# A change to a kernel

A Trainium2 kernel in raw Bass. Each change is traced through the code before it is run; then its result is given, and at the end why.

## The inputs

From the reference program:

~~~python
D_MODEL = 1024
BATCH = 1
SEQ = 1024
DEPTH = 1
N_MIXERS = 2
N_HGRN_LAYERS = (DEPTH + N_MIXERS - 1) // N_MIXERS
N_ATTN_LAYERS = (DEPTH - 1 + N_MIXERS - 1) // N_MIXERS
HGRN_HEAD_DIM = 128
HGRN_HEADS = D_MODEL // HGRN_HEAD_DIM
HGRN_CHUNK = 64
ATTN_HEADS = 16
ATTN_HEAD_DIM = D_MODEL // ATTN_HEADS
DILATED_GROUPS = ((128, 1), (512, 4), (2048, 16))
N_GROUPS = len(DILATED_GROUPS)
ATTN_BLOCK = 128
MLP_HIDDEN = 4 * D_MODEL
NORM_EPS = 1e-6
MIX_WIDTH = D_MODEL
CONV_WIDTH = MIX_WIDTH // 2
CONV_GROUPS = 8
CONV_K = 3
RET_WIDTH = MIX_WIDTH - CONV_WIDTH
RET_HEADS = 4
RET_HEAD_DIM = RET_WIDTH // RET_HEADS
RET_CHUNK = 128
ROPE_BASE = 10000.0
D_FF = 4 * D_MODEL
IN_COLS = 3 * CONV_WIDTH + 4 * RET_WIDTH
_drawn_inputs = setup_inputs
def setup_inputs(seed=0):
    out = dict(first_inputs(seed))
    for name, value in second_inputs(seed + 1).items():
        if name != "x":
            out[name + "_2"] = value
    return out
def setup_inputs(seed=0):
    import zlib
    import numpy as np
    out = dict(_drawn_inputs(seed))
    spreads = {}
    factors = {'hgrn_out_norm': 3.254, 'ret_norm_g_2': 3.215, 'norm_mlp': 2.721, 'conv_norm_g_2': 2.883}
    for name, (base, spread) in spreads.items():
        noise = np.random.default_rng([zlib.crc32(name.encode()), seed]).standard_normal(out[name].shape)
        drawn = base * np.exp(spread * noise) if base else spread * noise
        out[name] = __import__('jax').numpy.asarray(drawn.astype(out[name].dtype))
    for name, factor in factors.items():
        out[name] = (out[name] * factor).astype(out[name].dtype)
    return out
~~~

## The kernel

This version passes the check below. Parts that the changes do not touch are left out, as marked.

~~~python
from contextlib import ExitStack
import numpy as np
import concourse.bass as bass
from concourse import mybir
ALU = mybir.AluOpType
ACT = mybir.ActivationFunctionType
F32 = mybir.dt.float32
F32R = mybir.dt.float32r
U8 = mybir.dt.uint8
P = 128
D = 1024
S = 1024
KT = D // P
HALF = 512
NH = S // HALF
BLK = 128
NB = S // BLK
# ... lines 18 to 70 left out
        first = T_HGRN if n == 1 else T_HGRN2 + len(HG_ORDER) * (n - 2)
# ... lines 72 to 74 left out
    at = RET_ORDER.index(name)
# ... lines 76 to 87 left out
    n, stride, first = step
# ... lines 89 to 94 left out
    n, stride, first = step
# ... lines 96 to 98 left out
def build(nc, stream, x_t, gains, conv_w, lower_bound, head_rows, head_scalars, rope, ident_in, ones_in, masks_in, x_park, op_park, out_t):
    with ExitStack() as ctx:
        cursor = [(nc.sbuf_base + 63) // 64 * 64]
        def place(name, shape, dtype=F32, at=None):
            size = int(np.prod(shape[1:])) * (1 if dtype == U8 else 4)
            if at is None:
                at = cursor[0]
                cursor[0] += (size + 31) // 32 * 32
            return nc.alloc_sbuf_tensor_at(name, shape, dtype, offset=at)
# ... lines 108 to 111 left out
        def sem(name):
            return ctx.enter_context(nc.semaphore(name))
        KB = 1024
        at_x, at_r0, at_r1 = room(32 * KB), room(88 * KB), room(64 * KB)
        x_res = place("x_res", [P, KT, S], at=at_x)
        x_in = place("x_in", [P, KT, S], at=at_x)
        hi = [place(f"operand{r}_hi", [P, KT, S], F32R, at=a) for r, a in enumerate((at_r0, at_r1))]
        lo = [place(f"operand{r}_lo", [P, KT, S], F32R, at=a + 32 * KB) for r, a in enumerate((at_r0, at_r1))]
# ... lines 120 to 126 left out
        sq_sum = place("sq_sum", [P, NH, HALF], at=at_sum)
        g_in = place("g_in", [P, NH, HALF], at=at_sum)
        conv_u = place("conv_u", [P, S + 2], at=at_sum)
        at_work = at_r0 + 64 * KB
        work = place("work", [P, 4, HALF], at=at_work)
# ... lines 132 to 135 left out
        sig = place("sig", [P, NH, HALF], at=at_sig)
        sq_sum_g = place("sq_sum_g", [P, NH, HALF], at=at_inv)
# ... lines 138 to 140 left out
        gain = place("gain", [P, 9, KT])
# ... lines 142 to 144 left out
        G_MIX1, G_MLP1, G_MIX2, G_MLP2, G_FINAL, G_OUT1, G_OUT2, G_END1, G_END1_MIX2 = range(9)
# ... lines 146 to 162 left out
        op_hi = [place(f"wino{n}_hi", [P, 2, HALF], F32R, at=at_r1 + n * 8 * KB) for n in range(7)]
        op_lo = [place(f"wino{n}_lo", [P, 2, HALF], F32R, at=at_r1 + n * 8 * KB + 4 * KB) for n in range(7)]
        op_raw = [place(f"wino{n}", [P, 2, HALF], at=at_r1 + n * 8 * KB + 4 * KB) for n in range(7)]
        stage = place("stage", [P, 4, HALF], at=at_r1 + 56 * KB)
# ... lines 167 to 173 left out
        at_xop = [at_r0 + n * KB for n in (0, 8, 32, 40, 64, 72, 80)]
        xop_hi = [place(f"xop{n}_hi", [P, 2, HALF], F32R, at=at_xop[n]) for n in range(7)]
        xop_lo = [place(f"xop{n}_lo", [P, 2, HALF], F32R, at=at_xop[n] + 4 * KB) for n in range(7)]
        xop_raw = [place(f"xop{n}", [P, 2, HALF], at=at_xop[n] + 4 * KB) for n in range(7)]
        y_hi, y_lo = [None] * 7, [None] * 7
        for op, m, half in ((B11, 4, 0), (T1, 4, 1), (B21, 6, 0), (B22, 6, 1)):
            y_hi[op] = hi[0][:, m:m + 2, half * HALF:(half + 1) * HALF]
            y_lo[op] = lo[0][:, m:m + 2, half * HALF:(half + 1) * HALF]
        swapped = [place(f"swapped{n}", [P, 2, 2, HALF], F32R, at=at_x + n * 8 * KB) for n in range(len(SWAPPED))]
        for n, op in enumerate(SWAPPED):
            y_hi[op], y_lo[op] = swapped[n][:, 0], swapped[n][:, 1]
        y_raw = [None] * 8
        for n, op in enumerate((B11, B12, B21, T1)):
            y_raw[op] = place(f"y_raw{n}", [P, 2, HALF], at=at_r1 + (32 + 4 * n) * KB)
        for n, op in enumerate(SWAPPED):
            y_raw[op] = place(f"swapped_raw{n}", [P, 2, HALF], at=at_x + n * 8 * KB + 4 * KB)
        x_sq = place("x_sq", [P, NH, HALF], at=at_xop[T4])
# ... lines 191 to 196 stand in the diff
        r_k_t = place("ret_k_t", [P, NB, P], at=a + 4 * KB)
        r_v = place("ret_v", [P, NB, P], at=a + 8 * KB)
        r_state = place("ret_state", [P, NB, P], at=a + 12 * KB)
        a = at_r1 + 32 * KB
# ... lines 201 to 209 left out
        prod_ps = ctx.enter_context(nc.psum_tensor("prod_ps", [P, 4, HALF], F32))
# ... lines 211 to 221 left out
        prod = sem("prod")
# ... lines 223 to 256 left out
        s_ready = sem("s_ready")
        u_ready = sem("u_ready")
        u_high = sem("u_high")
        sq_ready = sem("sq_ready")
        norm_sum = sem("norm_sum")
# ... lines 262 to 268 stand in the diff
        qk_ready = sem("qk_ready")
        level_mixed = sem("level_mixed")
        level_fed = sem("level_fed")
        rms_paired = sem("rms_paired")
        rms_widened = sem("rms_widened")
# ... lines 274 to 284 left out
        banks = [prod_ps[:, n] for n in range(4)] + [side_ps[:, 0, 0:HALF], side_ps[:, 0, HALF:S]]
# ... lines 286 to 291 left out
        def plain_h(m):
            return [plain_raw[:, m + n % 2, (n // 2) * HALF:(n // 2 + 1) * HALF] for n in range(4)]
        Y_ORDER = SWAPPED + (T1,)
        PLAIN_ORDER = [piece for m in range(0, KT, 2) for piece in ((m, 0), (m + 1, 1), (m, 1), (m + 1, 0))]
        H_ORDER = (B11, T1, T2, B21, B22, T3, T4)
        def square_home(m, half):
            if m < X_WINO:
                return x_sq[:, half]
            if m < KT - 1:
                return x_raw[:, m + 1, half * HALF:(half + 1) * HALF]
            return stage[:, 0] if half else last_sq[:]
        early_product = side_ps[:, 0, HALF:S]
# ... lines 304 to 311 left out
        def _(sp):
# ... lines 313 to 323 left out
            def load_x(half, k):
                tok = slice(half * HALF, (half + 1) * HALF)
# ... lines 326 to 348 left out
            def mlp(u_before, u0, index):
# ... lines 350 to 353 left out
                def fetch_behind(g, r, u, n):
                    if n < 2:
                        sp.wait_ge(up_prod, at(g, 14, 7 * (first_up + r) + (3, 5)[n]))
                    else:
                        sp.wait_ge(prod, at(g, 16, 2 * (u0 + u) + 4))
# ... lines 359 to 403 left out
            for k in range(KT):
# ... lines 405 to 407 left out
                sp.dma_start(x_res[:, k], x_t[k]).then_inc(x_again[k], 16)
# ... lines 409 to 411 left out
            for half in range(NH):
                for k in range(KT):
                    tok = slice(half * HALF, (half + 1) * HALF)
                    sp.wait_ge(final_tile, half * KT + k + 1)
                    sp.dma_start(out_t[k, :, tok], x_res[:, k, tok]).then_inc(stored, 16)
            sp.wait_ge(stored, 16 * NH * KT)
        @block.gpsimd
        def _(pool):
            def split_unit(u, slot, slot_free=None):
# ... lines 421 to 423 left out
                elif not (isinstance(u, int) and u < 2):
                    pool.wait_ge(prod, u * 2 - 2)
                pool.sem_inc(high_begun, 1)
# ... lines 427 to 433 left out
            def split_after_late_start(u, slot, seen):
# ... lines 435 to 441 left out
                pool.wait_ge(prod, u * 2 - 2)
# ... lines 443 to 450 left out
            def split_pair(u, slot, q):
# ... lines 452 to 464 left out
                pool.sem_inc(high_made, 1)
            def split_upper(u, r):
                pool.wait_ge(w_landed[1], u * 8 + 8)
                pool.wait_ge(prod, u * 2 - 2)
                pool.sem_inc(high_begun, 1)
# ... lines 470 to 481 left out
            def split_both(u, q):
# ... lines 483 to 499 left out
                for slot in range(2):
                    low(a22_lo[slot][:], w_raw[:, slot, 6:8], more_hi[slot][:, 4:6], 7 + slot).then_inc(w_split, 1)
                    pool.sem_inc(high_made, 1)
            def split_mlp(u0, index):
# ... lines 504 to 516 left out
                    group(g, q)
                group(groups - 1, q)
                for slot in range(2):
                    split_unit(down + slot, slot, (up_prod, 7 * ((index + 1) * UP_PAIRS - 1) + 4))
                if index:
# ... lines 522 to 548 stand in the diff
                    ks = slice(part * KT // 4, (part + 1) * KT // 4)
                    pool.wait_ge(first_landed[u][part], 16)
                    high = nc.gpsimd.tensor_copy(w_hi[:, u, ks], w_raw[:, u, ks])
                    if part < 3:
                        high.then_inc(first_high[u], 1)
# ... lines 554 to 571 left out
        def _(pe):
# ... lines 573 to 577 left out
            def tiles(slot, half, region, ks, count=None, into=None):
                into = prod_ps[:, 2 * slot + half] if into is None else into
                act = slice(half * HALF, (half + 1) * HALF)
                for k in ks:
                    if count is not None:
                        pe.wait_ge(*count(k, half))
                    w_h, w_l = w_hi[:, slot, k], w_lo[:, slot, k]
                    a_h, a_l = hi[region][:, k, act], lo[region][:, k, act]
                    nc.tensor.matmul(into, w_h, a_h, start=(k == 0), stop=False)
                    nc.tensor.matmul(into, w_h, a_l, start=False, stop=False)
                    last = nc.tensor.matmul(into, w_l, a_h, start=False, stop=(k == KT - 1))
                return last
            def product(u, slot, half, region, count=None, mid=None):
                begin(u, slot, half)
                tiles(slot, half, region, range(KT // 2), count)
                if mid is not None:
                    mid()
                tiles(slot, half, region, range(KT // 2, KT), count).then_inc(prod, 1)
            def by_tile_then_half(ready, before):
                return lambda k, half: (ready, before + (2 * k + half + 1))
            def late_start(u, region, count, after):
                for b in range(4):
                    begin(u + b // 2, b // 2, b % 2)
                    last = tiles(b // 2, b % 2, region, range(KT - 1), count)
# ... lines 602 to 605 left out
                for b in range(4):
                    tiles(b // 2, b % 2, region, [KT - 1], count).then_inc(prod, 1)
            def units(u0, pairs, region, first=0):
                with pe.Fori(first, pairs) as j:
                    for slot in range(2):
                        for half in range(NH):
                            product(j * 2 + (u0 + slot), slot, half, region)
# ... lines 613 to 654 left out
            def norm_sums(t, count, total=flat_sum, chunks=range(NB)):
                all_taken(t)
                pe.wait_ge(norm_sum, count)
# ... lines 658 to 753 left out
            tiles_as_split(0, x_count).then_inc(prod, 1)
            tiles_as_split(1, None)
            tiles(0, 1, 0, range(KT), x_count).then_inc(prod, 1)
            tiles(1, 1, 0, range(KT)).then_inc(prod, 2)
# ... lines 758 to 761 left out
            tiles(0, 0, 0, range(KT // 2, KT - 1), into=early_product)
            norm_spread(T_NORM0 + 1, 1)
            tiles(0, 0, 0, [KT - 1], into=early_product).then_inc(prod, 1)
# ... lines 765 to 782 left out
            def wino(into, slot, which, operand, first):
                for kk in range(2):
                    w_h, w_l = weight(slot, which, kk)
                    a_h, a_l = operand[0][:, kk], operand[1][:, kk]
                    nc.tensor.matmul(into, w_h, a_h, start=first and kk == 0, stop=False, skip_group_check=not first)
                    nc.tensor.matmul(into, w_h, a_l, start=False, stop=False, skip_group_check=not first)
                    mm = nc.tensor.matmul(into, w_l, a_h, start=False, stop=kk == 1, skip_group_check=not first)
# ... lines 790 to 793 left out
            def end_sums(half):
                t = T_NORM4 + 2 * half
                (pair_free if half else all_taken)(t)
                pe.wait_ge(norm_sum, 6 + half)
# ... lines 798 to 804 left out
            def last_down(u, h_count, order):
                def piece(n, ks, count=None):
                    m, half = order[n]
                    act = slice(half * HALF, (half + 1) * HALF)
                    into = prod_ps[:, 2 * (m % 2) + half]
                    for k in ks:
                        if count is not None:
                            pe.wait_ge(*count(k, half))
                        at_w = 4 * (m % 2) + k
                        w_h, w_l = w_hi[:, m // 2 % 2, at_w], w_lo[:, m // 2 % 2, at_w]
                        a_h, a_l = hi[1][:, k, act], lo[1][:, k, act]
                        nc.tensor.matmul(into, w_h, a_h, start=k == 0, stop=False)
                        nc.tensor.matmul(into, w_h, a_l, start=False, stop=False)
                        mm = nc.tensor.matmul(into, w_l, a_h, start=False, stop=k == WINO - 1)
                    return mm
# ... lines 820 to 822 left out
                def whole(n):
# ... lines 824 to 826 left out
                    pe.wait_ge(evac, 2 * u + ahead + 1)
                    piece(n, range(WINO)).then_inc(prod, 1)
                pe.wait_ge(w_split, u + 1)
                pe.wait_ge(evac, 2 * u - 4)
                for n in (0, 2, 3):
# ... lines 832 to 841 stand in the diff
                    for n in range(13, 16):
                        whole(n)
                    return
                end_sums(0)
                whole(13)
# ... lines 847 to 851 left out
            def mlp(u0, index, before, h_before, t_norm, count, roots):
# ... lines 853 to 872 left out
                def pairs(g):
                    for p in range(PAIRS):
# ... lines 875 to 905 left out
                        wino(bank_a[p % 2], slot, S3, h_op[T3], False).then_inc(prod, 2)
                def upper(into, i, half, first, start, mid=None):
                    act = slice(half * HALF, (half + 1) * HALF)
                    for kk in range(KT - X_WINO):
# ... lines 910 to 912 left out
                        if kk == 2 and mid is not None:
# ... lines 914 to 924 left out
                def first_up_pair(u, into, after_p3, after_p7):
# ... lines 926 to 950 left out
                    wino(b_u, 0, A22, x_op[T4], False).then_inc(prod, 2)
                    upper(b_v, 0, 1, False, True).then_inc(up_prod, 1)
                    upper(b_u, 1, 0, False, True).then_inc(prod, 2)
                def up_pair(g, r, q, u, into, both_split=True, new=False, behind_down=False, fetched=False, in_last=None):
                    b_u, b_v, b_w = into[:3]
                    u += u0
                    def half(bank, slot, which, op, first, part, y_wait=None):
# ... lines 958 to 962 left out
                        if slot and y_wait is not None:
                            if new:
                                pe.wait_ge(y_ready, 4 * index + (2, 1, 3, 4)[y_wait])
                            elif fetched and y_wait:
                                pe.wait_ge(op_back[y_wait - 1], at(g, 16, 16 * (first_group + 1)))
                        return wino(bank, slot, which, (x_op, y_op)[slot][op], first and slot == 0)
                    def both(*product, y_wait=None):
                        half(bank, 0, *product)
                        return half(bank, 1, *product, y_wait=y_wait)
# ... lines 972 to 997 left out
                    half(b_u, 0, A22, T4, False, None).then_inc(prod, 2)
# ... lines 999 to 1001 left out
                    half(b_u, 1, A22, T4, False, None, 3).then_inc(prod, 2)
# ... lines 1003 to 1006 left out
                first_up_pair(u0, near_banks, lambda: norm_sums(t_norm, count), lambda: norm_spread(t_norm + 1, roots))
# ... lines 1008 to 1012 left out
                def h_count(k, half):
                    return h_ready, h_before + PLAIN_ORDER.index((k, half)) + 1
                last_down(u, h_count, LAST_ORDER if index else TILE_ORDER)
            mlp(U_MLP1, 0, 32, 0, T_NORM1, 2, HEADS1 + 2)
            def ret_old(n, name):
                pair = all_taken(ret_step(n, name))
                if name == "v":
                    pe.wait_ge(v_t_ready, n + 1)
                    turn(pair, r_v_t)
                elif name == "kv":
                    blocks_128(pair, lambda c: r_k_t[:, c], lambda c: r_v[:, c], NB - 1)
                elif name == "o":
                    pe.wait_ge(states_ready, n + (HEADS1 + 1))
                    outputs(pair, r_v, r_s, r_state, r_qx)
                else:
                    pe.wait_ge(o_normed, n + (HEADS1 + 1))
                    turn(pair, o_keep)
            def ret_new(n, name):
                first_k = isinstance(n, int) and n == 0 and name == "k"
                pair = (pair_free if first_k else all_taken)(ret_step(n, name))
                if name == "scores":
                    pe.wait_ge(qk_ready, n + (HEADS1 + 1))
                    blocks_128(pair, lambda c: r_k[:, c * BLK:(c + 1) * BLK],
                               lambda c: r_q[:, c * BLK:(c + 1) * BLK])
                else:
# ... lines 1038 to 1045 stand in the diff
                    sums((T_NORM2 + n) % 2, total, chunks=half_chunks(half), finished=half == 1)
            def both_norms():
                pe.wait_ge(rms_paired, 1)
                norm_spread(T_NORM2 + 2, HEADS1 + 3, 1)
                spread((T_NORM2 + 3) % 2)
            def ret_iteration(n, par, first=False):
                u = n * 3 + U_IN2
                s0, s1 = par, 1 - par
                def old(name):
# ... lines 1055 to 1066 stand in the diff
                product(u + 2, s0, 0, 0)
                if not first:
                    ret_new(n, "scores")
                product(u + 2, s0, 1, 0, mid=None if first else lambda: ret_old(n - 1, "back"))
                if first:
# ... lines 1072 to 1079 left out
            product(U_G2, 0, 0, 0, mid=lambda: ret_old(last_head, "v"))
            ret_old(last_head, "kv")
            product(U_G2, 0, 1, 0)
            ret_old(last_head, "o")
            product(U_G2 + 1, 1, 0, 0)
            product(U_G2 + 1, 1, 1, 0)
            product(U_G2 + 2, 0, 0, 0)
            ret_old(last_head, "back")
            product(U_G2 + 2, 0, 1, 0)
            for half in range(NH):
                product(U_G2 + 3, 1, half, 0)
# ... lines 1091 to 1100 left out
            for j in range(CONV_TILES):
                for part in range(3):
                    u = U_CONV + 3 * j + part
                    product(u, u % 2, 0, 0)
                    if j and part == 1:
                        conv_spread(j - 1)
                    product(u, u % 2, 1, 0, mid=(lambda: conv_sums(j - 1)) if j and part == 0 else None)
# ... lines 1108 to 1113 left out
        def _(dve):
            def tokens(half):
                return slice(half * HALF, (half + 1) * HALF)
            def bank(slot, half):
                return prod_ps[:, 2 * slot + half]
            def wait_prod(u, half):
                dve.wait_ge(prod, u * 2 + (half + 1))
# ... lines 1121 to 1125 left out
            def factor(t, chunks=slice(0, NB)):
                nc.vector.tensor_scalar(one_norm[:, chunks], done_step(t)[:, chunks], 1.0 / D, EPS,
                                        ALU.mult, ALU.add).then_inc(taken(t), 1)
# ... lines 1129 to 1134 left out
            def scaled(dst, u, slot, half, product=None):
                wait_prod(u, half)
                nc.vector.tensor_tensor(dst, bank(slot, half) if product is None else product, inv_rms[:, tokens(half)], ALU.mult
                                        ).then_inc(evac, 1)
            nc.vector.memset(sig[:, 0], 0.0).then_inc(warm, 1)
            nc.vector.memset(sq_sum[:], 0.0)
            dve.wait_ge(gains_in, 16)
            def add_squares(half, slot, total, count):
                dve.wait_ge(sq_ready, count)
                return nc.vector.tensor_tensor(total[:, half], total[:, half], work[:, slot], ALU.add)
            def low_part(src, m, half, region, gain_row, count):
                dve.wait_ge(u_high, count)
                nc.vector.scalar_tensor_tensor(
                    lo[region][:, m, tokens(half)], src[:, m, tokens(half)], gain[:, gain_row, m:m + 1],
                    hi[region][:, m, tokens(half)].bitcast(F32), ALU.mult, ALU.subtract
                ).then_inc(u_ready, 1)
            def add_first(n):
# ... lines 1152 to 1155 left out
                add_squares(n // KT, n % 4, sq_sum, n + 1).then_inc(sq_added, 1)
# ... lines 1157 to 1176 left out
            dve.sem_inc(norm_sum, 1)
# ... lines 1178 to 1181 left out
            dve.sem_inc(taken(T_NORM0 + 1), 1)
# ... lines 1183 to 1189 left out
            def gate_mul(o, gain_row, h, half, count):
                dve.wait_ge(g_sig, count)
# ... lines 1192 to 1198 left out
            def gate_low(h, half, count):
                dve.wait_ge(u_high, count)
# ... lines 1201 to 1203 left out
            def norm_factor(count):
                dve.wait_ge(o_squared, count)
# ... lines 1206 to 1216 left out
            def hgrn_iteration(n, par):
# ... lines 1218 to 1293 left out
                if older:
                    step = hgrn_step(n, "kv")
                    kv = done_step(step).rearrange("p (c v) -> p c v", c=NB)
                    nc.vector.tensor_copy(h_state[:, 1], kv[:, 0])
                    for c in range(1, NB - 1):
                        dve.drain()
                        last = nc.vector.scalar_tensor_tensor(
                            h_state[:, c + 1], h_state[:, c], h_d[LEVELS - 1][:, c:c + 1], kv[:, c],
                            ALU.mult, ALU.add)
                    last.then_inc(taken(step), 1)
                    dve.drain()
                    dve.sem_inc(states_ready, 1)
# ... lines 1306 to 1330 left out
                if project:
                    dve.wait_ge(gates, n * 2 + 2)
                    at = slice(n, n + 1) if static else bass.ds(n, 1)
                    nc.vector.tensor_scalar(h_d[0][:], h_d[0][:], lb[:, 4, at], lb[:, 3, at], ALU.mult, ALU.add)
# ... lines 1335 to 1352 left out
            def gate(u0, o, gain_row, h, half, g_before, high_before):
                gate_take(u0, h, half)
                gate_mul(o, gain_row, h, half, g_before + 2 * h + half + 1)
                gate_low(h, half, high_before + 2 * h + half + 1)
            for h in range(6, HEADS1):
                for half in range(NH):
                    gate(U_G1, ho, G_OUT1, h, half, 0, 16)
            def advance(u0, make_operand, gain_row, high_before, sq_before, with_gain=False):
                dve.drain()
# ... lines 1362 to 1379 stand in the diff
                        if half == 0 and m % 2 == 0 and m < 2 * len(SWAPPED):
                            dve.wait_ge(x_back[m // 2], 16 * PARKS[0])
                        nc.vector.tensor_tensor(x_res[:, m, tokens(half)], bank(m % 2, half),
                                                x_res[:, m, tokens(half)], ALU.add).then_inc(evac, 1)
# ... lines 1384 to 1392 stand in the diff
            def weight_sums(landed, slot_free, slot):
                dve.wait_ge(w_landed[slot], landed)
                dve.wait_ge(*slot_free)
                raw, made = w_raw[:, slot], s12[slot]
                nc.vector.tensor_tensor(made[:, 0:2], raw[:, 4:6], raw[:, 6:8], ALU.add)
# ... lines 1398 to 1408 left out
            def advance_to_mlp(u0, index, gain_row, high_before, sq_before, t_norm, reload=False):
                dve.drain()
                nc.vector.memset(sq_sum[:], 0.0)
                def finish(m, half):
                    n = 2 * m + half + 1
                    if m >= X_WINO:
                        low_part(x_res, m, half, 0, gain_row, high_before + n)
                    dve.wait_ge(sq_ready, sq_before + n)
                    nc.vector.tensor_tensor(sq_sum[:, half], sq_sum[:, half], square_home(m, half), ALU.add)
# ... lines 1418 to 1438 left out
                def first_weights():
                    u = u0 + KT
                    weight_sums(u * 8 + 16, (prod, 2 * u - 2), 0)
# ... lines 1442 to 1444 left out
                for m in range(KT):
                    for half in range(NH):
# ... lines 1447 to 1449 left out
                        nc.vector.tensor_tensor(x_res[:, m, tokens(half)], bank(m % 2, half),
                                                x_res[:, m, tokens(half)], ALU.add).then_inc(evac, 1)
                        if m or half:
                            finish(*divmod(2 * m + half - 1, 2))
                        if (m, half) in extra:
                            extra[m, half]()
                finish(KT - 1, 1)
                dve.drain()
                dve.sem_inc(norm_sum, 1)
# ... lines 1459 to 1461 left out
                for n, (op, other) in enumerate(((T2, T1), (T3, B12))):
# ... lines 1463 to 1475 left out
            def mlp(u0, index, h_before, t_norm, finish):
# ... lines 1477 to 1490 left out
                def take(g, p, name, m, half, src):
# ... lines 1492 to 1494 left out
                    nc.vector.tensor_tensor(x_res[:, m, tokens(half)], src, x_res[:, m, tokens(half)],
                                            ALU.add).then_inc(down_taken, 1)
                def nothing():
                    pass
                def finish_up(g, r, u, b, h, before22=nothing, before12=nothing, before21=nothing, before11=nothing,
# ... lines 1500 to 1520 left out
                    nc.vector.tensor_tensor(c22, b_u, c22, ALU.add).then_inc(up_taken, 1)
# ... lines 1522 to 1567 left out
                def take_pairs(g):
                    for p in range(PAIRS):
# ... lines 1570 to 1587 left out
                        dve.wait_ge(prod, at(g, 16, 2 * (u0 + 6 + p) + 2))
                        nc.vector.tensor_tensor(x_res[:, m + 1, tokens(1)], a, x_res[:, m + 1, tokens(1)],
                                                ALU.add).then_inc(evac, 2)
# ... lines 1591 to 1632 left out
                dve.sem_inc(taken(t_norm + 1), 1)
# ... lines 1634 to 1637 left out
            nc.vector.tensor_scalar(tok_rms[:, 0, :, 0], done_step(t)[:, 0:NB], 1.0 / D, EPS,
                                    ALU.mult, ALU.add).then_inc(taken(t), 1)
# ... lines 1640 to 1677 left out
            def ret_states(n):
                step = ret_step(n, "kv")
                kv = done_step(step).rearrange("p (c v) -> p c v", c=NB)
# ... lines 1681 to 1688 left out
                dve.sem_inc(states_ready, 1)
            def ret_out(n):
# ... lines 1691 to 1693 left out
                dve.sem_inc(o_kept, 1)
# ... lines 1695 to 1702 left out
            def ret_iteration(n, par, first=False):
                u, s0, s1 = n * 3 + U_IN2, par, 1 - par
# ... lines 1705 to 1720 left out
                dve.sem_inc(qk_ready, 1)
# ... lines 1722 to 1736 left out
                dve.sem_inc(v_t_ready, 1)
# ... lines 1738 to 1769 left out
            def conv_factor(j):
                t = T_CONV + 2 * j
                nc.vector.tensor_scalar(tok_rms[:, 0].rearrange("p c g -> p (c g)"),
                                        done_step(t)[:, 0:2 * NB], 1.0 / CONV_GROUP, EPS,
                                        ALU.mult, ALU.add).then_inc(taken(t), 1)
# ... lines 1775 to 1781 left out
            def conv_y(j):
# ... lines 1783 to 1786 left out
                dve.sem_inc(y_full, 2)
# ... lines 1788 to 1793 left out
            for j in range(CONV_TILES):
# ... lines 1795 to 1821 left out
                dve.sem_inc(o_kept, 1)
# ... lines 1823 to 1826 left out
            def last_advance(u0):
# ... lines 1828 to 1830 left out
                def take(n):
# ... lines 1832 to 1834 left out
                    dve.wait_ge(prod, 2 * u0 + n + 1)
                    nc.vector.tensor_tensor(x_res[:, m, tokens(half)], bank(m % 2, half),
                                            x_res[:, m, tokens(half)], ALU.add).then_inc(evac, 1)
                def add(n):
# ... lines 1839 to 1841 left out
                def half_summed():
                    dve.drain()
                    dve.sem_inc(norm_sum, 1)
# ... lines 1845 to 1877 left out
        def _(act):
            act.dma_start(gain[:, 0:8], gains).then_inc(gains_in, 16)
# ... lines 1880 to 1882 left out
            def tokens(half):
                return slice(half * HALF, (half + 1) * HALF)
# ... lines 1885 to 1887 left out
            def high_part(src, m, half, gain_row):
                nc.scalar.activation(hi[0][:, m, tokens(half)], src[:, m, tokens(half)], ACT.Copy,
                                     scale=gain[:, gain_row, m:m + 1]).then_inc(u_high, 1)
            def first_square(n):
                if n >= 4:
                    act.wait_ge(sq_added, n - 3)
                nc.scalar.activation(work[:, n % 4], x_in[:, n % KT, tokens(n // KT)], ACT.Square).then_inc(sq_ready, 1)
# ... lines 1895 to 1905 left out
            def root(count, view):
                act.wait_ge(var_ready, count)
# ... lines 1908 to 1910 left out
            nc.scalar.activation(inv_rms[:, HALF:S], side_ps[:, 1, HALF:S], ACT.Copy).then_inc(half_spread, 1)
            def sigmoid_g(u0, h, half):
                act.wait_ge(evac, 2 * (u0 + h) + half + 1)
                nc.scalar.activation(sig[:, half], g_in[:, half], ACT.Sigmoid).then_inc(g_sig, 1)
# ... lines 1915 to 1917 left out
            def squares_o(count):
                act.wait_ge(o_kept, count - HEADS1)
                nc.scalar.activation(o_sq[:], o_keep[:], ACT.Square).then_inc(o_squared, 1)
# ... lines 1921 to 1941 left out
            def take_o(n):
                step = hgrn_step(n, "o")
                o = done_step(step)
                nc.scalar.activation(o_sq[:], o, ACT.Square).then_inc(o_squared, 1)
                nc.scalar.activation(o_keep[:], o, ACT.Copy).then_inc(taken(step), 1)
            def take_back(n):
# ... lines 1948 to 1951 left out
                act.sem_inc(heads_back, 1)
            def hgrn_iteration(n, par):
# ... lines 1954 to 1963 left out
                def f_sigmoids(half):
                    act.wait_ge(evac, g + (half + 3))
                    nc.scalar.activation(h_d[0][:, tokens(half)], h_k[par][:, tokens(half)], ACT.Sigmoid)
                    nc.scalar.activation(h_k[par][:, tokens(half)], h_k[par][:, tokens(half)], ACT.Sigmoid,
                                         scale=-1.0).then_inc(gates, 1)
# ... lines 1969 to 2042 left out
                gate_high(j)
            def advance(u0, make_operand, gain_row, with_gain=False):
                for m in range(KT):
                    for half in range(NH):
# ... lines 2047 to 2061 stand in the diff
                act.wait_ge(w_sum, sums_made)
                nc.scalar.activation(w_hi[:, slot, 4:8], s12[slot][:], ACT.Copy).then_inc(w_high, 1)
            def high_s34(slot, sums_made):
                act.wait_ge(w_sum, sums_made)
                nc.scalar.activation(more_hi[slot][:, 0:4], s34[slot][:], ACT.Copy).then_inc(w_high, 1)
            def high_a22(slot):
                nc.scalar.activation(more_hi[slot][:, 4:6], w_raw[:, slot, 6:8], ACT.Copy).then_inc(w_high, 1)
            def weight_highs(landed, slot_free, slot, sums_before, fourth=None):
                act.wait_ge(w_landed[slot], landed)
                act.wait_ge(prod, slot_free)
# ... lines 2072 to 2077 left out
            def advance_to_mlp(u0, index, gain_row):
# ... lines 2079 to 2083 left out
                def scale(m, half):
                    op = (B21, B22)[half] if m >= 2 else (B11, T3)[half]
                    nc.scalar.activation(xop_raw[op][:, m % 2], x_res[:, m, tokens(half)], ACT.Copy,
                                         scale=gain[:, gain_row, m:m + 1]).then_inc(x_scaled, 1)
                for m in range(KT):
                    for half in range(NH):
                        act.wait_ge(evac, 2 * (u0 + m) + half + 1)
                        if m < X_WINO:
                            scale(m, half)
                        else:
                            high_part(x_res, m, half, gain_row)
                        nc.scalar.activation(square_home(m, half), x_res[:, m, tokens(half)], ACT.Square
                                             ).then_inc(sq_ready, 1)
# ... lines 2097 to 2099 left out
                        elif (m, half) == (2, 0):
                            high_of(T1, 1)
                        elif (m, half) == (3, 1):
# ... lines 2103 to 2108 left out
                            act.sem_inc(u_high, 2 * X_WINO)
                        elif (m, half) == (6, 1):
# ... lines 2111 to 2113 left out
            def mlp(u0, index, count, finish):
# ... lines 2115 to 2124 left out
                def relu_copy(g, r, u, h, b):
                    act.wait_ge(prod, at(g, 16, 2 * (u0 + u) + 4))
# ... lines 2127 to 2130 left out
                def squares_early(g, r, h, then=None):
                    for n, at_h in enumerate((0, 3)):
                        act.wait_ge(h_made, at(g, 4, 2 * (first_up + r) + n + 1))
                        nc.scalar.activation(h[at_h], h[at_h], ACT.Square).then_inc(h_sq, 1)
                        if then is not None:
                            then(n)
                def squares_late(g, r, u, h, b, then=None, between=None, behind=None):
                    act.wait_ge(evac, at(g, 16, 2 * (u0 + u) + 2))
                    nc.scalar.activation(h[2], h[2], ACT.Square).then_inc(h_sq, 1)
# ... lines 2140 to 2147 left out
                    nc.scalar.activation(h[1], h[1], ACT.Square).then_inc(h_sq, 1)
# ... lines 2149 to 2152 left out
                def unit_free(g, u):
                    act.wait_ge(prod, at(g, 16, 2 * (u0 + u) - 2))
# ... lines 2155 to 2225 left out
                def scale_new():
                    row = (G_MLP1, G_MLP2)[index]
                    for op, m, half in ((B11, 4, 0), (B12, 4, 1), (B21, 6, 0)):
                        for kk in range(2):
                            part = nc.scalar.activation(y_raw[op][:, kk], x_res[:, m + kk, tokens(half)], ACT.Copy,
                                                        scale=gain[:, row, m + kk:m + kk + 1])
# ... lines 2232 to 2291 left out
            act.wait_ge(prod, 2 * U_IN2)
# ... lines 2293 to 2321 left out
            def last_squares(u0):
                for n, (m, half) in enumerate(LAST_ORDER):
                    act.wait_ge(evac, 2 * u0 + n + 1)
                    nc.scalar.activation(work[:, 2 * ((n + 1) % 2)], x_res[:, m, tokens(half)], ACT.Square
                                         ).then_inc(sq_ready, 1)
# ... lines 2327 to 2330 left out
    first = ("P1", "P5", "P6", "P2", "P3")
# ... lines 2332 to 2343 left out
def retention_constants():
    scale = np.float32(P ** -0.5)
# ... lines 2346 to 2357 left out
    half = P // 2
# ... lines 2359 to 2435 left out
~~~

## The check

Each version is built for the chip and then run in the instruction-level simulator with its race detector on. The run must end, and the outputs must be finite and agree with the reference within bounds. A version can fail by a data race, a semaphore race, a deadlock, NaN or inf, wrong values, a read of memory that it has not written, or a refusal by the build. The simulator fills memory that was never written with NaN and refuses most reads of bytes that still belong to an earlier tile.

## Change 1, to the kernel above

~~~diff
--- before.py
+++ after.py
@@ -191,6 +191,11 @@
         x_raw = place("x_raw", [P, KT, S], at=at_r0 + 32 * KB)
         last_sq = place("last_sq", [P, HALF], at=at_sig + 2 * KB)
         plain_raw = place("plain_raw", [P, KT, S], at=at_r1 + 32 * KB)
+        LATE_PIECES = tuple((n, gained) for n in range(10, 2 * KT) for gained in range(2))
+        late_sq = place("late_sq", [P, 8, HALF], at=at_r0 + 72 * KB)
+        def late_home(n, gained):
+            i = LATE_PIECES.index((n, gained))
+            return late_sq[:, i] if i < 8 else work[:, i - 8]
         ro = place("ret_o", [P, HEADS2, S], at=at_r1)
         a = at_r1 + 16 * KB
         r_s = place("ret_scores", [P, NB, BLK], at=a)
@@ -262,7 +267,6 @@
         var_ready = sem("var_ready")
         root_ready = sem("root_ready")
         sq_added = sem("sq_added")
-        gained_added = sem("gained_added")
         h_high = sem("h_high")
         h_ready = sem("h_ready")
         q_sig, gates, g_sig = sem("q_sig"), sem("gates"), sem("g_sig")
@@ -522,27 +526,14 @@
                     for j in range(2, PAIRS):
                         split_unit(down + j, j % 2, (prod, 2 * down + 4 * (j - 1)))
                     return
-                def add_gained(m):
-                    pool.wait_ge(sq_ready, 32 + 4 * m + 4)
-                    if m:
-                        pool.wait_ge(gained_added, m)
-                    nc.gpsimd.tensor_tensor(sq_sum_g[:, 1], sq_sum_g[:, 1], sig[:, m % 2], ALU.add
-                                            ).then_inc(gained_added, 1)
-                add_gained(0)
                 split_unit(down + 2, 0, (prod, 2 * down + 4))
-                add_gained(1)
-                add_gained(2)
                 split_unit(down + 3, 1, (prod, 2 * down + 8))
                 pool.wait_ge(w_split, down + PAIRS)
                 pool.sem_inc(w_split, PAIRS)
                 pool.sem_inc(high_made, PAIRS)
                 for slot in range(2):
                     pool.sem_inc(w_landed[slot], 16 * PAIRS // 2)
-                add_gained(3)
-                add_gained(4)
                 split_unit(U_IN2, 0, (prod, 2 * down + 12))
-                for m in range(5, KT):
-                    add_gained(m)
                 split_unit(U_IN2 + 1, 1)
             for u in range(2):
                 for part in range(4):
@@ -832,10 +823,12 @@
                     piece(n, (0, 1), h_count)
                 pe.wait_ge(evac, 2 * u - 2)
                 piece(1, (0, 1), h_count)
-                for n in range(4):
+                for n in range(2):
                     piece(n, (2,), h_count)
-                for n in range(4):
+                for n in range(2):
                     piece(n, (3,), h_count).then_inc(prod, 1)
+                for n in range(2, 4):
+                    piece(n, (2, 3), h_count).then_inc(prod, 1)
                 for n in range(4, 13):
                     whole(n)
                 if order is not LAST_ORDER:
@@ -1038,8 +1031,6 @@
                     turn(pair, r_k)
             def both_sums(half):
                 pe.wait_ge(norm_sum, 3 + half)
-                if half:
-                    pe.wait_ge(gained_added, KT)
                 for n, total in enumerate((flat_sum, flat_sum_g)):
                     if half == 0:
                         pair_free(T_NORM2 + n)
@@ -1055,12 +1046,13 @@
                     return None if first else lambda: ret_old(n - 1, name)
                 count = by_tile_then_half(u_ready, 48) if first else None
                 product(u, s0, 0, 0, count, mid=old("v"))
+                if not first:
+                    ret_old(n - 1, "kv")
+                product(u, s0, 1, 0, count)
                 if first:
                     both_sums(0)
+                    both_sums(1)
                 else:
-                    ret_old(n - 1, "kv")
-                product(u, s0, 1, 0, count, mid=(lambda: both_sums(1)) if first else None)
-                if not first:
                     ret_old(n - 1, "o")
                 product(u + 1, s1, 0, 0, mid=both_norms if first else None)
                 product(u + 1, s1, 1, 0)
@@ -1362,18 +1354,20 @@
                 nc.vector.memset(sq_sum[:], 0.0)
                 if with_gain:
                     nc.vector.memset(sq_sum_g[:], 0.0)
-                def finish(m, half, low_last=False):
+                def add_late(piece, gained):
+                    half = piece % 2
+                    dve.wait_ge(sq_ready, sq_before + 2 * piece + gained + 1)
+                    total = sq_sum_g if gained else sq_sum
+                    nc.vector.tensor_tensor(total[:, half], total[:, half], late_home(piece, gained), ALU.add)
+                def finish(m, half):
                     n = 2 * m + half + 1
-                    if make_operand and not low_last:
+                    if make_operand:
                         low_part(x_res, m, half, 0, gain_row, high_before + n)
-                    if with_gain:
+                    if not with_gain:
+                        add_squares(half, 2 * (n % 2), sq_sum, sq_before + n)
+                    elif (n - 1, 0) not in LATE_PIECES:
                         add_squares(half, 2 * (n % 2), sq_sum, sq_before + 2 * n - 1)
-                        if half == 0:
-                            add_squares(half, 2 * (n % 2) + 1, sq_sum_g, sq_before + 2 * n)
-                    else:
-                        add_squares(half, 2 * (n % 2), sq_sum, sq_before + n)
-                    if make_operand and low_last:
-                        low_part(x_res, m, half, 0, gain_row, high_before + n)
+                        add_squares(half, 2 * (n % 2) + 1, sq_sum_g, sq_before + 2 * n)
                 for m in range(KT):
                     for half in range(NH):
                         wait_prod(u0 + m, half)
@@ -1384,9 +1378,16 @@
                         if m or half:
                             finish(*divmod(2 * m + half - 1, 2))
                 if with_gain:
+                    for piece, gained in LATE_PIECES:
+                        if piece % 2 == 0:
+                            add_late(piece, gained)
                     dve.drain()
                     dve.sem_inc(norm_sum, 1)
-                finish(KT - 1, 1, with_gain)
+                finish(KT - 1, 1)
+                if with_gain:
+                    for piece, gained in LATE_PIECES:
+                        if piece % 2:
+                            add_late(piece, gained)
                 dve.drain()
                 dve.sem_inc(norm_sum, 1)
             X_ORDER = (B11, T1, B21, B22, T2, T3, T4)
@@ -2047,15 +2048,13 @@
                         act.wait_ge(evac, 2 * (u0 + m) + half + 1)
                         if make_operand:
                             high_part(x_res, m, half, gain_row)
-                        slot = 2 * ((half + 1) % 2)
-                        nc.scalar.activation(work[:, slot], x_res[:, m, tokens(half)], ACT.Square
-                                             ).then_inc(sq_ready, 1)
+                        slot, n = 2 * ((half + 1) % 2), 2 * m + half
+                        late = with_gain and (n, 0) in LATE_PIECES
+                        nc.scalar.activation(late_home(n, 0) if late else work[:, slot], x_res[:, m, tokens(half)],
+                                             ACT.Square).then_inc(sq_ready, 1)
                         if with_gain:
-                            if half and m >= 2:
-                                act.wait_ge(gained_added, m - 1)
-                            into = sig[:, m % 2] if half else work[:, slot + 1]
-                            nc.scalar.activation(into, x_res[:, m, tokens(half)], ACT.Square,
-                                                 scale=gain[:, G_END1, m:m + 1]).then_inc(sq_ready, 1)
+                            nc.scalar.activation(late_home(n, 1) if late else work[:, slot + 1], x_res[:, m, tokens(half)],
+                                                 ACT.Square, scale=gain[:, G_END1, m:m + 1]).then_inc(sq_ready, 1)
             def high_raw(slot):
                 nc.scalar.activation(w_hi[:, slot, 0:4], w_raw[:, slot, 0:4], ACT.Copy).then_inc(w_high, 1)
             def high_s12(slot, sums_made):
~~~

### Trace

1. The hunks in order.
 - (a) `LATE_PIECES`, `late_sq` at `at_r0 + 72 * KB`, and `late_home` are new.
 - (b) Semaphore `gained_added` goes.
 - (c) Pool loses all `add_gained` calls.
 - (d) PE `last_down` regroups pieces 0..3.
 - (e) `both_sums` loses its `gained_added` wait.
 - (f) `ret_iteration` moves `both_sums(1)` behind the whole product.
 - (g) DVE `advance` gets `add_late`, and `finish` skips the late pieces.
 - (h) DVE runs two loops of late adds, even then odd.
 - (i) ACT squares late pieces into `late_home`.

2. Space and indices. `range(10, 16)` by 2 gives 12 entries. Indices 0..7 are pieces 10..13 in `late_sq`, 8 x 2 KiB = 16 KiB, at 72..88 KiB of region 0. `room(88 * KB)` ends there. Indices 8..11 map piece 14 to `work[:, 0]`, `work[:, 1]` and piece 15 to `work[:, 2]`, `work[:, 3]`. `work` holds 64..72 KiB. No total grows.

3. Who held 72..88 KiB? `at_xop` lists 72 and 80, operands of the upper products. ACT writes piece 10 after `act.wait_ge(evac, 2 * (u0 + m) + half + 1)`, and that evacuation waits for `prod` of piece 10. Matmuls complete in program order, so every earlier upper product has finished reading. Tensors placed in left-out lines (rope, masks, `more_hi`, `s12`) cannot be checked there.

4. Does piece 14 overwrite `work[:, 0:2]` early? Piece 9 (m=4, half 1) used slot 0. Its add is in `finish(4, 1)`, issued after evacuation 10 and before evacuation 11. ACT waits for evacuation 14 before writing, and the Vector queue is strict FIFO. Piece 15 against piece 8 is the same with slot 2. Both close on the `evac` wait.

5. Early pieces. Piece 0: ACT uses slot 2*((0+1)%2) = 2 and 3; DVE has n = 1, slot 2*(1%2) = 2 and 3. Piece 9: ACT 0 and 1; DVE n = 10, slot 0 and 1. Waits are `sq_before + 2*n - 1` and `+ 2*n`: 19 and 20 for piece 9, and ACT increments twice per piece. `add_late(10, 0)` waits for 21, `(15, 1)` for 32. Counts match, and 32 per advance is the old total.

6. Pool removal. The waits that leave are `sq_ready` and Pool's own `gained_added`. The latter stood between two Pool adds into `sq_sum_g[:, 1]`, ordering each read of the total behind the previous write. Those adds now belong to DVE. The `w_split`, `high_made` and `w_landed` increments keep their order. ACT's wait for `gained_added` protected `sig`, which this path no longer writes.

7. PE `last_down`. Piece 0 and 1 run ks (0,1), then (2,), then (3,); pieces 2 and 3 run (0,1), then (2, 3). Each bank starts at k == 0 and stops at k == 3, as `WINO - 1` must be for the old (3,) to end a piece. `prod` still rises 0, 1, 2, 3. `h_count` waits only on h tiles, which do not depend on these products. No cycle.

8. `both_sums`. Half 0 waits for `norm_sum` 3, half 1 for 4. DVE raises 3 after the even adds and 4 after the odd ones, each behind `dve.drain()`. PE first runs `product(u, s0, 1, 0, count)`, needing the low part of piece 15. DVE issues that in `finish(KT - 1, 1)` with no need of PE's sums. Even adds need only ACT squares, released by evacuations already done. No deadlock appears.

9. The early totals on DVE. How is the add of piece 8 into `sq_sum[:, 0]` ordered behind the add of piece 6? Add 6 precedes evacuation 8 in the queue, ACT waits for evacuation 8 before its square, and DVE waits for that square's `sq_ready`. The chain passes through semaphores. `add_late(10, 0)` is covered likewise behind add 8, through evacuation 10. The memsets are covered through evacuation 0.

10. The late totals. The even loop issues in a row: (10,0) into `sq_sum[:, 0]`, (10,1) into `sq_sum_g[:, 0]`, (12,0) into `sq_sum[:, 0]`, (12,1), (14,0), (14,1). Add (12,0) reads the total that (10,0) wrote two instructions before. What orders them? Its wait is `sq_before + 25`, raised by ACT after evacuation 12. All evacuations, 15 included, were issued before the loop, so that wait can pass before (10,0) ends. There is no `dve.drain()` between the adds and no increment on them. The chain of step 9 is gone.

11. Is this order needed? The Trainium skill's VectorE page says the pipeline flush does not make a same-engine read-after-write safe, and names a semaphore, one intervening DVE op or strict ordering as what removed the stale reads it measured. One op does intervene here, so the chip may give right values. It is no semaphore ordering, though. The code treats such chains as needing one: `dve.drain()` before each `h_state[:, c + 1]` step, and Pool's own wait in the removed block. A detector that accepts only waits and drains reports (12,0) against (10,0).

12. The odd loop repeats it: (13,0) reads `sq_sum[:, 1]` from (11,0), (15,0) from (13,0), again without a drain. The first, (11,0), is covered behind add 9 by evacuation 11 and also by the drain after the even loop.

13. Remaining accesses. PE reads half 0 of the totals while DVE writes half 1; the bytes are disjoint. The `late_sq` operands are F32 in SBUF and legal for ACT and DVE. `add_late` reads bytes ACT wrote under the same `late_home` name.

14. Weighing. Slots, counts, PE order and progress hold. The unordered chain of the late totals exists on every schedule, since nothing ties consecutive late adds, and it is met first at (12,0). The uncertainty is whether the detector counts queue order with one instruction between as enough. The forecast is a data race on `sq_sum[:, 0]` between DVE adds; hidden tensors at 72..88 KiB are a smaller risk of the same kind.

Verdict before the run: it fails with a data race (chance of passing: 32 in 100).

### Result

The version failed with a data race.

~~~text
RaceCondition: Single-core race (core 0)
READ(sq_sum_59) without proper synchronization with prior op WRITE(sq_sum_59) which is DVE instruction #1272, but this READ is only synchronized with DVE instructions through #1268.
Prior Instruction I-11363 : DVE TensorTensor wait:S[sq_ready]>=53 out=[dt.float32@sq_sum_59_set:[[1024, 128], [1, 512]]] in=[dt.float32@sq_sum_59_set:[[1024, 128], [1, 512]], dt.float32@late_sq_162_set:[[4096, 128], [1, 512]]] op=AluOpType.add 
Current Instruction I-11367 : DVE TensorTensor wait:S[sq_ready]>=57 out=[dt.float32@sq_sum_59_set:[[1024, 128], [1, 512]]] in=[dt.float32@sq_sum_59_set:[[1024, 128], [1, 512]], dt.float32@late_sq_162_set+2048:[[4096, 128], [1, 512]]] op=AluOpType.add 
~~~

## Trying a fix

Step 10 found it, step 12 its odd twin. `sq_before` is 32: the waits 53 (32 + 21) and 57 (32 + 25) are `add_late(10, 0)`, I-11363, and `add_late(12, 0)`, I-11367, on `sq_sum`. A drain before each late piece covers both loops and both totals.

~~~diff
--- before.py
+++ after.py
@@ -1356,4 +1356,6 @@
                     nc.vector.memset(sq_sum_g[:], 0.0)
                 def add_late(piece, gained):
+                    if not gained:
+                        dve.drain()
                     half = piece % 2
                     dve.wait_ge(sq_ready, sq_before + 2 * piece + gained + 1)
~~~

Each late piece now starts behind a drain, so every add reads a total whose last write has finished, in `sq_sum` and `sq_sum_g` alike. The two adds between drains touch different totals. No count or address changes, and a drain waits only for earlier Vector work, so no cycle arises. What remains is a fault that the race hid, such as a left-out tensor reusing `late_sq` or `work` while the odd adds still read them. That is the smaller risk. Chance of passing: 84 in 100.

The patched version passed the check.

The run confirms that the late totals of both loops pass once drained; the patched version was not run on a chip. It cures the fault: each add to a total follows the previous one's completion. The drains before pieces 10 and 11 give more order than needed, since `evac` waits and the drain behind the even loop already cover them. The change stays whole.

## Why change 1 failed

The deciding rule is in the message: program order on DVE does not synchronise a read with a prior write. In the passing kernel, each next DVE add into a half waited for a square that ACT started only after a later `evac`, raised behind the earlier add; Pool's adds into `sq_sum_g[:, 1]` were ordered by their own wait for `gained_added`.

The Trainium skill's VectorE page reports that one intervening DVE op removed the staleness it measured. `(10, 1)` intervenes, so likely only the checker objects; this pair was not run on a chip.

The trace in hindsight. The forecast before the first run was right, and step 10 decided it. The result settles step 11's open doubt: the checker does not accept queue order with one add between. Step 12's odd pairs were not reached in the failing run; by the code they lacked a drain too, and the patched version orders them. The clearance of 72..88 KiB in step 3 rested on left-out lines; the patched version keeps the same `late_sq`, and the simulator found no fault there. Step 7 relied on left-out code for what raises the count that `h_count` waits for.

To carry over. When accumulating adds are moved out of a loop whose per-trip semaphore handshake ordered them, check each read of the total for a drain or a wait raised after the previous add, even on one engine.
